# Transformer encoder layer with two-kind attention and product-key expert retrieval

A Trainium2 kernel in raw Bass, and a series of changes to it. Each change is traced through the code, then its result is given.

The kernel normalizes eight 128-row tiles in the order `ORDER`, tiles 1 to 7 and then tile 0, writes each transposed into one of two 128-column halves of `nT`, computes keys and values from it, and spills all but tile 0 to `nt_d`. It then runs five groups of one or two tiles through queries, two kinds of attention, gating, output projection and top-k key retrieval. The expert rows of earlier tiles are processed in slots that `merge` places between the steps of a later group. Each engine has its own instruction stream. Matmul results for most stages go through four PSUM banks counted by `s_full` and `s_free`, and attention is ordered by its own counters such as `s_S`, `s_exp`, `s_T`, `s_pta` and `s_pv`.

## The inputs

The reference program's inputs, by name, type and shape:

~~~text
x: float32 [1, 1024, 1024]
g_mix: float32 [1, 1024]
w_in: float32 [1, 1024, 3584]
b_gate: float32 [1, 2048]
q_norm_g: float32 [1, 64]
k_norm_g: float32 [1, 64]
rel_bias: float32 [32, 8]
sink: float32 [1, 8]
w_branch_a: float32 [1, 512, 1024]
w_branch_b: float32 [1, 512, 1024]
w_out: float32 [1, 1024, 1024]
g_ffn: float32 [1, 1024]
peer_wq: float32 [1, 1024, 2048]
peer_subkeys: float32 [1, 8, 2, 128, 128]
peer_u: float32 [1, 16384, 1024]
peer_v: float32 [1, 16384, 1024]
g_final: float32 [1024]
~~~

## The kernel

This version passes the check below. Parts that the changes do not touch are left out, as marked.

~~~python
from contextlib import ExitStack
import numpy as np
import concourse.bass as bass
from concourse import mybir
F32 = mybir.dt.float32
U32 = mybir.dt.uint32
ALU = mybir.AluOpType
ACT = mybir.ActivationFunctionType
AX = mybir.AxisListType.X
P = 128
S = 1024
D = 1024
DK = D // P
NT = S // P
SIZES = [1, 2, 2, 2, 1]
GROUPS = len(SIZES)
FIRST = [sum(SIZES[:g]) for g in range(GROUPS)]
GT = max(SIZES)
GS = GT * P
LOOPED = SIZES[-1]
SLOTTED = NT - LOOPED
GROUP = [g for g in range(GROUPS) for _ in range(SIZES[g])]
HD = 64
NH = 8
NPAIR = 4
NKEYS = 128
TOPK = 16
SL = NH * TOPK
NEXP = NKEYS * NKEYS
EPS = 1e-6
SCALE = HD ** -0.5
NEG = -1e30
LOW = -3.0e38
WC = 256
NW = 3
NU = 5
NV = 5
ND = 4
RING = 16
SLU = [len(range(i, SL, NU)) for i in range(NU)]
SLV = [len(range(i, SL, NV)) for i in range(NV)]
Q_OFF, KA_OFF, QB_OFF, KB_OFF, GA_OFF, GB_OFF = 0, 512, 768, 1280, 1536, 2560
ORDER = list(range(SIZES[0], NT)) + list(range(SIZES[0]))
LAG = 20
ON_PE = [n % 8 in (0, 3, 6) for n in range(SL)]
ON_PE_LOOP = [True] * SL
def host_tables():
# ... lines 48 to 63 left out
    hot[32, ~inside] = 1
    return {"ident": np.eye(P, dtype=f), "rope": rope, "hot": hot,
            "iota": np.broadcast_to(np.arange(16, dtype=f), (P, 16)).copy()}
def weight_chunks():
    out = [("k1",), ("k2",)]
    for g in range(GROUPS):
        out += [("q", g, 0), ("q", g, 1), ("qb", g, 0), ("qb", g, 1)]
        for cp in range(4):
            out += [("ga", g, cp), ("gb", g, cp), ("pab", g, cp)]
        out += [("wo", g, oc) for oc in range(4)]
        out += [("wq", g, h) for h in range(NH)]
    return out
def product_keys():
    out = [("vec",)] + [("line", h) for h in range(NH)]
# ... lines 78 to 84 left out
    for g in range(GROUPS):
# ... lines 86 to 90 left out
        out += [("wo", g, oc, tt) for oc in range(4) for tt in range(SIZES[g])]
        out += [("xt", g, tt, b) for tt in range(SIZES[g]) for b in range(2)]
        out += [("sk", g, b) for b in range(4)]
        for i in range(2 * NH + 1):
            if i < 2 * NH:
                out.append(("wq", g, i))
            if i >= 1:
                out.append(("sc", g, i - 1))
    return out
def front_steps(g):
    n = SIZES[g]
    out = [("q", 4.0)] * (2 * n) + [("qb", 1.7 * n)] * NPAIR + [("qt", 1.0)] * NPAIR
    out += [("scores a", 4.0)] * (2 * n * NH) + [("scores b", 2.5)] * (2 * n * NH) + [("end", 1.5)] * 2
    out += [("gate", 1.7 * n), ("branch", 0.9 * n)] * (2 * DK) + [("wo", 3.4)] * (4 * n) + [("norm", 4.0)] * (n + 1) + [("sk", 2.0)]
    out += [("first key", 1.7)] * n + ([("key", 1.9)] * (2 * n) + [("pair", 2.3)] * n) * NH
    out += [("expert", 4.5)] * (4 * n)
    return out
def slots_after(g):
    steps = front_steps(g)
    whole, total = sum(c for _, c in steps), SIZES[g - 1] * SL + (LAG + 1 if g == GROUPS - 1 else 0)
    out, done, spent = [], 0, 0.0
    for _, c in steps:
        spent += c
        out.append(int(total * spent / whole + 1e-9) - done)
        done += out[-1]
    return out
def merge(g, front, experts):
    for n, _ in zip(slots_after(g) if g else [0] * len(front_steps(g)), front):
        for _ in range(n):
            next(experts)
    for _ in front:
        raise AssertionError("more front steps than front_steps says")
    if g == GROUPS - 1:
        for _ in experts:
            raise AssertionError("more slots than slots_after says")
def encoder_kernel(nc, x, g_mix, w_in, b_gate, q_norm_g, k_norm_g, rel_bias, sink, w_branch_a, w_branch_b,
                   w_out, g_ffn, peer_wq, peer_subkeys, peer_u, peer_v, g_final,
                   ident_d, rope_d, hot_d, iota_d, out):
    line_d = nc.dram_tensor("line_scratch", (NH, P, 4 * P), F32)
    nt_d = nc.dram_tensor("nt_scratch", (P, DK, S), F32)
    h_d = nc.dram_tensor("h_scratch", (S, D), F32)
    xn_d = nc.dram_tensor("xn_scratch", (S, D), F32)
# ... lines 133 to 138 left out
    outr = out[0].rearrange("(t p) d -> t p d", p=P)
    h_r = h_d.ap().rearrange("(t p) d -> t p d", p=P)
    xn_r = xn_d.ap().rearrange("(t p) d -> t p d", p=P)
    u_tab, v_tab = peer_u[0], peer_v[0]
    CH = {c: n for n, c in enumerate(weight_chunks())}
    keys = product_keys()
    BANKS = [0, 1, 4, 5]
    SLOT = {}
    for n, k in enumerate(keys):
        SLOT[k] = (n % 4, n // 4)
    with ExitStack() as ctx:
        def sb(name, shape, dt=F32):
            return ctx.enter_context(nc.sbuf_tensor(name, shape, dt))
        def sem(name):
            return ctx.enter_context(nc.semaphore(name))
        ps = ctx.enter_context(nc.psum_tensor("ps", [P, 8, 512], F32))
# ... lines 155 to 221 left out
        skr = mixT[:, 4:8, :].rearrange("p k n -> p (k n)").rearrange("p (h n) -> p h n", n=P)
        hg = oT[:, :, :].rearrange("p k n -> p (k n)").rearrange("p (t d) -> p t d", t=GT)
        gfin = sb("gfin", [P, D])
        acc = ps[:, 6:8, :].rearrange("p b n -> p (b n)")
        s_const = sem("s_const")
        s_rbs = sem("s_rbs")
# ... lines 228 to 239 left out
        s_ntl = sem("s_ntl")
        s_vab = sem("s_vab")
        s_uc = sem("s_uc")
        s_hms = sem("s_hms")
        s_hrt = sem("s_hrt")
        s_kr = sem("s_kr")
        s_qr = sem("s_qr")
        s_S = sem("s_S")
        s_stt = sem("s_stt")
        s_mx = sem("s_mx")
        s_exp = sem("s_exp")
        s_T = sem("s_T")
        s_pta = sem("s_pta")
        s_pv = sem("s_pv")
        s_on = sem("s_on")
        s_ot = sem("s_ot")
        s_oT = sem("s_oT")
        s_hx = sem("s_hx")
        s_gf = sem("s_gf")
        s_hs = [sem(f"s_hs{i}") for i in range(2)]
        s_xn = sem("s_xn")
        s_skl = sem("s_skl")
        s_cidx = sem("s_cidx")
        s_gsh = sem("s_gsh")
        s_gex = sem("s_gex")
        s_dve = sem("s_dve")
        s_mixd = sem("s_mixd")
        s_spill = [sem(f"s_spill{i}") for i in range(GT)]
        s_xc = [sem(f"s_xc{i}") for i in range(2)]
        s_hc = [sem(f"s_hc{i}") for i in range(2)]
# ... lines 270 to 290 left out
        NCONST = 10
        WLOADS = {"pab": 2, "qb": 4}
        CHUNKS = weight_chunks()
        LAST_USE = {}
        for c in CHUNKS:
            if c[0] in ("k1", "k2"):
                LAST_USE[c] = ("kv", NT - 1)
            elif c[0] == "q":
                LAST_USE[c] = c + (SIZES[c[1]] - 1,)
            elif c[0] == "qb":
                LAST_USE[c] = ("qb", c[1], 2 * c[2] + 1)
            elif c[0] in ("ga", "gb", "pab"):
                LAST_USE[c] = ("pb" if c[0] == "pab" else c[0], c[1], 2 * c[2] + 1)
            elif c[0] == "wo":
                LAST_USE[c] = c + (SIZES[c[1]] - 1,)
            else:
# ... lines 307 to 310 left out
            w_count[c] = tot[n % NW]
        def weights(c):
            return wbuf[:, CH[c] % NW]
        def bank(key):
            return ps[:, BANKS[SLOT[key][0]], :]
        def wait_full(eng, key):
            b, u = SLOT[key]
            eng.wait_ge(s_full[b], u + 1)
        def freed(ins, key):
            return ins.then_inc(s_free[SLOT[key][0]], 1)
        def xtile(p):
            return ubuf[p][:] if p < NU else vbuf[p - NU][:]
        def norm_slot(p):
            return (p - (NT - SIZES[0])) % GT
        def attention_steps(g):
            a, count = 2 * NH * FIRST[g], [NH * FIRST[g]] * 2
            for kind in range(2):
                for tt in range(SIZES[g]):
                    for n8 in range(NH):
                        yield a, kind, tt, n8 // 2, n8 % 2, count[kind], g
                        a += 1
                        count[kind] += 1
        def window(T):
            return max(T - 1, 0), min(T + 1, NT - 1)
        LAST_QT = {g: ("qt", g, NPAIR - 1) for g in range(GROUPS)}
        def wait_free(eng, *ks):
            for b in range(4):
                uses = [SLOT[k][1] for k in ks if SLOT[k][0] == b]
                if uses:
                    eng.wait_ge(s_free[b], max(uses) + 1)
        def queries_of(g):
            return [("q", g, c, tt) for c in range(2) for tt in range(SIZES[g])]
        def users(t, n, ring):
            if n >= ring:
                return t, n - ring
            return (t - 1, SL - 1 - (SL - 1 - n) % ring) if type(t) is not int or t else None
        def added(t, n, on_pe):
            pat = [x == on_pe for x in ON_PE]
            if type(t) is int and t < NT - LOOPED:
                return t * sum(pat) + sum(pat[:n + 1]) + RING
            loop = [x == on_pe for x in ON_PE_LOOP]
            return (NT - LOOPED) * sum(pat) + sum(loop[:n + 1]) + RING + (t - (NT - LOOPED)) * sum(loop)
        @block.sync
        def _(sp):
# ... lines 355 to 366 left out
            def load_weights(c):
# ... lines 368 to 371 left out
                if c[0] == "k1":
                    sp.dma_start(dst, win[:, :, KA_OFF:KA_OFF + WC]).then_inc(done, 16)
                elif c[0] == "k2":
                    sp.dma_start(dst, win[:, :, KB_OFF:KB_OFF + WC]).then_inc(done, 16)
                elif c[0] == "q":
                    sp.dma_start(dst, win[:, :, Q_OFF + c[2] * WC:Q_OFF + (c[2] + 1) * WC]).then_inc(done, 16)
                elif c[0] == "qb":
                    for jj in range(2):
                        for half in range(2):
                            o = QB_OFF + (half * 4 + 2 * c[2] + jj) * HD
                            sp.dma_start(dst[:, :, (2 * jj + half) * HD:(2 * jj + half + 1) * HD],
                                         win[:, :, o:o + HD]).then_inc(done, 16)
                elif c[0] in ("ga", "gb"):
                    o = (GA_OFF if c[0] == "ga" else GB_OFF) + c[2] * WC
                    sp.dma_start(dst, win[:, :, o:o + WC]).then_inc(done, 16)
                elif c[0] == "pab":
                    sp.dma_start(dst[:, 0:4, :], wpa[:, :, c[2] * WC:(c[2] + 1) * WC]).then_inc(done, 16)
                    sp.dma_start(dst[:, 4:8, :], wpb[:, :, c[2] * WC:(c[2] + 1) * WC]).then_inc(done, 16)
                elif c[0] == "wo":
                    sp.dma_start(dst, wout[:, :, c[2] * WC:(c[2] + 1) * WC]).then_inc(done, 16)
                else:
                    sp.dma_start(dst, wqd[:, :, c[2] * WC:(c[2] + 1) * WC]).then_inc(done, 16)
            load_weights(("k1",))
            load_weights(("k2",))
            sp.dma_start(gfin[:], g_final.partition_broadcast(P)).then_inc(s_gfin, 16)
            load_weights(("q", 0, 0))
            for h in range(NH):
                wait_free(sp, ("line", h))
                sp.dma_start(line_d.ap()[h], line[:, h % 2, :]).then_inc(s_line[h % 2], 16)
            for p in range(2, NT + 2):
                q = p - 2
                if q < NT - SIZES[0]:
                    T = ORDER[q]
                    wait_free(sp, ("nt", q, 0), ("nt", q, 1))
                    b = norm_slot(q)
                    sp.dma_start(nt_d.ap()[:, :, T * P:(T + 1) * P], nT[:, :, b * P:(b + 1) * P]).then_inc(s_spill[b], 16)
            def load_bias(g):
                for h in range(NH):
                    if h == 0:
                        sp.wait_ge(s_line[0], 16 * NH // 2)
                        sp.wait_ge(s_line[1], 16 * NH // 2)
                        wait_full(sp, ("line", NH - 1))
                        if g:
                            sp.wait_ge(s_cidx, FIRST[g])
                    sp.dma_start(bias[:, h, :], bass.AP(line_d, h * P * 4 * P + P - 1, [[4 * P - 1, P], [1, 3 * P]])).then_inc(s_bias, 16)
            def store_normed(g, tt):
                sp.wait_ge(s_xn, FIRST[g] + tt + 1)
                b = (FIRST[g] + tt) % 2
                sp.dma_start(h_r[FIRST[g] + tt], hg[:, tt, :]).then_inc(s_hs[b], 16)
                sp.dma_start(xn_r[FIRST[g] + tt], xt[:, b, :]).then_inc(s_hs[b], 16)
            def front(g):
                n = SIZES[g]
                ahead = [CH[("q", g, 0)] + NW if g else NW]
                def loads(upto):
                    while ahead[0] <= CH[upto] + NW and ahead[0] < len(CHUNKS):
                        load_weights(CHUNKS[ahead[0]])
                        ahead[0] += 1
# ... lines 429 to 441 left out
                for c in range(DK):
                    for _ in range(3):
                        yield
                    if c % 2:
                        if c == DK - 1:
                            wait_full(sp, ("pb", g, DK - 1))
                            for tt in range(n):
                                sp.dma_start(hg[:, tt, :], xr[FIRST[g] + tt]).then_inc(s_hx, 16)
                            sp.wait_ge(s_mixd, DK * (g + 1))
                            sp.wait_ge(s_oT, 2 * FIRST[g] + 2 * n)
                            sp.dma_start(gffn, g_ffn[0].partition_broadcast(P)).then_inc(s_gf, 16)
                            if g + 1 < GROUPS:
                                f, m = FIRST[g + 1], SIZES[g + 1]
                                for i in range(GT):
                                    sp.wait_ge(s_spill[i], 16 * sum(norm_slot(q) == i for q in range(NT - SIZES[0])))
                                sp.dma_start(nT[:, :, 0:m * P], nt_d.ap()[:, :, f * P:(f + m) * P]).then_inc(s_ntl, 16)
                        loads(("pab", g, c // 2))
                    yield
                for oc in range(4):
                    for tt in range(n):
                        if tt == n - 1:
                            loads(("wo", g, oc))
                        yield
                for tt in range(n):
                    store_normed(g, tt)
                    if tt == 0:
                        sp.dma_start(skr, peer_subkeys[0].rearrange("h c n e -> n (h c) e")).then_inc(s_skl, 16)
# ... lines 469 to 471 left out
                for i in range(2 * NH + 1):
                    if i % 2:
                        loads(("wq", g, i // 2))
                    for _ in range(n * (2 if i and i % 2 == 0 else 1)):
                        yield
                for _ in range(4 * n):
                    yield
            def load_expert_tile(t):
                b = t % 2
                sp.wait_ge(s_hs[b], 32 * (t // 2 + 1))
                sp.dma_start(xcur[:, b, :], xn_r[t]).then_inc(s_xc[b], 16)
                sp.dma_start(hcur[:, b, :], h_r[t]).then_inc(s_hc[b], 16)
            def store_expert_tile(t):
                sp.wait_ge(s_y, t + 1)
                sp.dma_start(outr[t], hcur[:, t % 2, :]).then_inc(s_out[t % 2], 16)
                sp.wait_ge(s_out[t % 2], 16 * (t // 2 + 1))
            def experts():
# ... lines 489 to 491 left out
                for m in range(SLOTTED * SL + LAG + 1):
                    t, r = divmod(m - LAG - 8 - SL, SL)
                    if r == 0 and 0 <= t < SLOTTED - 1:
                        store_expert_tile(t)
                    for t in load_at.get(m, []):
# ... lines 497 to 509 left out
            with sp.Fori(0, LOOPED) as t:
                sp.dma_start(xcur[:, 0, :], xn_d.ap()[bass.ds((t + t0) * P, P), :]).then_inc(s_xl, 16)
                sp.dma_start(hcur[:, 0, :], h_d.ap()[bass.ds((t + t0) * P, P), :]).then_inc(s_hl, 16)
                sp.wait_ge(s_y, t + t0 + 1)
                sp.nop(nofuse=True)
# ... lines 515 to 518 left out
        def _(pe):
            def claim(key):
                b, u = SLOT[key]
                if u:
                    pe.wait_ge(s_free[b], u)
                return bank(key)
            def full(ins, key):
                ins.then_inc(s_full[SLOT[key][0]], 1)
            def have(c):
                pe.wait_ge(s_w[CH[c] % NW], w_count[c])
                return weights(c)
            pe.wait_ge(s_const, 16 * NCONST)
            o = claim(("vec",))
            full(pe.transpose(o[:, 0:24], vrow[:], ident[0:24, 0:24]), ("vec",))
            pe.wait_ge(s_rbb, 1)
            for h in range(NH):
                o = claim(("line", h))
                full(pe.matmul(o, rbb[:, h, :], hot, start=True, stop=True), ("line", h))
            def norm_t(p):
                pe.wait_ge(s_xs, p + 1)
                for b in range(2):
                    o = claim(("nt", p, b))
                    for q in range(4):
                        ins = pe.transpose(o[:, q * P:(q + 1) * P], xtile(p)[:, (4 * b + q) * P:(4 * b + q + 1) * P], ident[:])
                    full(ins, ("nt", p, b))
            def kv(p):
                tl = norm_slot(p)
                w1, w2 = have(("k1",)), have(("k2",))
                wait_free(pe, ("nt", p, 0), ("nt", p, 1))
                o = claim(("kv", p))
                nt = nT[:, :, tl * P:(tl + 1) * P]
                for k in range(DK):
                    pe.matmul(o[:, 0:256], nt[:, k, :], w1[:, k, :], start=k == 0, stop=k == DK - 1)
                for k in range(DK):
                    pe.matmul(o[:, 256:384], nt[:, k, :], w2[:, k, P:2 * P], start=k == 0, stop=k == DK - 1)
                for k in range(DK):
                    ins = pe.matmul(o[:, 384:512], w2[:, k, 0:P], nt[:, k, :], start=k == 0, stop=k == DK - 1)
                full(ins, ("kv", p))
            def key_t(p):
                pe.wait_ge(s_kr, p + 1)
                o = claim(("kt", p))
                full(pe.transpose(o[:, 0:P], kr[:, p % 2, :], ident[:]), ("kt", p))
# ... lines 561 to 567 left out
            def queries(g):
# ... lines 569 to 571 left out
                for c in range(2):
                    w = have(("q", g, c))
                    for tt in range(n):
                        o = claim(("q", g, c, tt))
                        for k in range(DK):
                            ins = pe.matmul(o[:, 0:WC], nT[:, k, tt * P:(tt + 1) * P], w[:, k, :], start=k == 0, stop=k == DK - 1)
                        full(ins, ("q", g, c, tt))
                        yield
                for j in range(NPAIR):
                    w = have(("qb", g, j // 2))
                    o = claim(("qb", g, j))
                    for k in range(DK):
                        ins = pe.matmul(o[:, 0:n * P], w[:, k, (j % 2) * P:(j % 2 + 1) * P], nT[:, k, 0:n * P], start=k == 0, stop=k == DK - 1)
                    full(ins, ("qb", g, j))
                    yield
# ... lines 587 to 593 left out
            def scores(a, kind, tt, j, half, n, g):
                T = FIRST[g] + tt
                hp = slice(64 * half, 64 * half + 64)
                q = qxT[hp, kind * NPAIR + j, tt * P:(tt + 1) * P]
                if kind == 0:
                    if tt == j == half == 0:
                        for b in range(4):
# ... lines 601 to 604 left out
                    for b in range(2):
                        ins = pe.matmul(ps[:, b, :], q, kaT[hp, b * 512:(b + 1) * 512], start=True, stop=True)
                else:
                    lo, hi = window(T)
                    if tt == 0 and j == 0:
                        pe.wait_ge(s_exp, a - half)
                    else:
                        pe.wait_ge(s_stt, n - 1)
                    ins = pe.matmul(ps[:, a % 2, 0:(hi - lo + 1) * P], q, kbT[hp, lo * P:(hi + 1) * P], start=True, stop=True)
                ins.then_inc(s_S, 1)
            def prob_t(a, kind, tt, j, half, n, g):
                T = FIRST[g] + tt
                pe.wait_ge(s_exp, a + 1)
                if a:
                    pe.wait_ge(s_pta, a)
                if kind == 0:
                    for b in range(8):
                        ins = pe.transpose(ps[:, 2 + b // 4, (b % 4) * P:(b % 4 + 1) * P], pb[:, a % 2, b * P:(b + 1) * P], ident[:])
                else:
                    lo, hi = window(T)
                    for b in range(hi - lo + 1):
                        ins = pe.transpose(ps[:, 2, b * P:(b + 1) * P], pb[:, a % 2, b * P:(b + 1) * P], ident[:])
                ins.then_inc(s_T, 1)
            def values(a, kind, tt, j, half, n, g):
                T = FIRST[g] + tt
                tile = a // NH
                pe.wait_ge(s_pta, a + 1)
                if a:
                    pe.wait_ge(s_on, a)
                if n % NH == 0 and tile >= 2:
                    pe.wait_ge(s_oT, tile - 1)
                lo, hi = (0, NT - 1) if kind == 0 else window(T)
                for b in range(lo, hi + 1):
                    ins = pe.matmul(ps[:, 4 + tile % 2, (n % NH) * HD:(n % NH + 1) * HD], pt[:, (b - lo) * P:(b - lo + 1) * P],
                                    vab[:, b, kind * P + half * HD:kind * P + (half + 1) * HD], start=b == lo, stop=b == hi)
                ins.then_inc(s_pv, 1)
            def out_t(tile):
                pe.wait_ge(s_on, NH * (tile + 1))
                for q in range(4):
                    ins = pe.transpose(ps[:, 4 + tile % 2, q * P:(q + 1) * P], otok[:, tile % 2, q * P:(q + 1) * P], ident[:])
                ins.then_inc(s_ot, 1)
            def attention(g):
                steps = list(attention_steps(g))
                wait_free(pe, *[(k, g, j) for k in ("qt", "qb") for j in range(NPAIR)])
                wait_free(pe, *[(k, p) for k in ("kt", "kv") for p in range(NT)])
                for i in range(len(steps) + 1):
                    if i < len(steps):
                        scores(*steps[i])
                    yield
                    if i:
                        prob_t(*steps[i - 1])
                    if i > 1 and (i - 1) % NH == 0:
                        out_t(steps[i - 1][0] // NH - 1)
                    if i:
                        values(*steps[i - 1])
                    if i == len(steps):
                        out_t(steps[-1][0] // NH)
                    yield
# ... lines 663 to 681 left out
            def project_out(g):
                pe.wait_ge(s_mixd, DK * (g + 1))
                for oc in range(4):
                    w = have(("wo", g, oc))
                    for tt in range(SIZES[g]):
                        o = claim(("wo", g, oc, tt))
                        for k in range(DK):
                            ins = pe.matmul(o[:, 0:WC], mixT[:, k, tt * P:(tt + 1) * P], w[:, k, :], start=k == 0, stop=k == DK - 1)
                        full(ins, ("wo", g, oc, tt))
                        yield
# ... lines 692 to 729 left out
            def front(g):
                for stage in (queries, attention, gating, project_out, retrieve):
                    yield from stage(g)
            def add_row(t, n, pattern, first):
                i = sum(pattern[:n])
                pe.wait_ge(s_diag, added(t, n, True))
                pe.nop(nofuse=True)
                pe.wait_ge(s_v_row[n % NV], t * 16 * SLV[n % NV] + 16 * (n // NV + 1))
                for j in range(2):
                    ins = pe.matmul(acc[:, j * 512:(j + 1) * 512], diag[i % ND][:], vbuf[n % NV][:, j * 512:(j + 1) * 512],
                                    start=first, stop=False, skip_group_check=True)
                ins.then_inc(s_vp, 1)
            def experts():
                for m in range(SLOTTED * SL + LAG + 1):
                    v = m - LAG
                    if 0 <= v < SLOTTED * SL and ON_PE[v % SL]:
                        t, n = v // SL, v % SL
                        first = not any(ON_PE[:n])
                        if first:
                            pe.wait_ge(s_yq, t + 1)
                        add_row(t, n, ON_PE, first)
                    yield
# ... lines 752 to 762 left out
        def _(act):
            for p in range(NT):
                act.wait_ge(s_x[p], 16)
                if p:
                    act.wait_ge(s_ssq, p)
                act.activation(pt, xtile(p), ACT.Square, accum_out=st[:, p:p + 1]).then_inc(s_ssq, 1)
            act.wait_ge(s_msq, 1)
            act.activation(st[:, 16:24], st[:, 8:16], ACT.Sqrt).then_inc(s_rt, 1)
# ... lines 771 to 775 left out
            def head_copies(n, src, width, key):
                b = n % 2
                if n >= 2:
                    act.wait_ge(s_kr, min(n - 1, NT))
                    if n - 1 > NT:
                        act.wait_ge(s_qr, n - 1 - NT)
                act.copy(uu[:, b, 0:width], src).then_inc(s_uc, 1)
                freed(act.activation(usq[:, b, 0:width], src, ACT.Square), key)
            def head_root(n, nh):
                act.wait_ge(s_hms, n + 1)
                act.activation(hst[:, 1, 0:nh], hst[:, 0, 0:nh], ACT.Sqrt).then_inc(s_hrt, 1)
            for p in range(NT + 2):
                if 1 <= p <= NT:
# ... lines 789 to 791 left out
                    o = bank(key)
                    act.copy(vab[:, T, :], o[:, 128:384]).then_inc(s_vab, 1)
                    act.copy(kbT[:, T * P:(T + 1) * P], o[:, 384:512]).then_inc(s_vab, 1)
                    head_copies(q, o[:, 0:P], P, key)
                    head_root(q, 2)
# ... lines 797 to 800 left out
            def queries(g):
# ... lines 802 to 808 left out
                for j in range(NPAIR):
                    key = ("qb", g, j)
                    wait_full(act, key)
                    freed(act.copy(qxT[:, NPAIR + j, 0:w], bank(key)[:, 0:w]), key)
                    yield
                for j in range(NPAIR):
                    key = ("qt", g, j)
                    wait_full(act, key)
                    freed(act.copy(qxT[:, j, 0:w], bank(key)[:, 0:w]), key)
                    yield
            def exps(a, kind, tt, j, half, n, g):
                T = FIRST[g] + tt
                act.wait_ge(s_mx, a + 1)
                if a - 2 * NH * FIRST[g] >= 2:
                    act.wait_ge(s_T, a - 1)
                neg, rs = st[:, 24 + a % 4:25 + a % 4], st[:, 28 + a % 4:29 + a % 4]
                if kind == 0:
                    act.activation(pb[:, a % 2, :], ps[:, 0:2, :].rearrange("p b n -> p (b n)"), ACT.Exp, bias=neg, scale=SCALE,
                                   accum_out=rs).then_inc(s_exp, 1)
                else:
                    lo, hi = window(T)
                    w = (hi - lo + 1) * P
                    h = half * 4 + j
                    act.activation(st[:, 32 + a % 4:33 + a % 4], sinkb[:, h:h + 1], ACT.Exp, bias=neg)
                    act.activation(pb[:, a % 2, 0:w], pb[:, a % 2, 0:w], ACT.Exp, bias=neg, accum_out=rs).then_inc(s_exp, 1)
            def prob_copy(a, kind, tt, j, half, n, g):
                act.wait_ge(s_T, a + 1)
                if a:
                    act.wait_ge(s_pv, a)
                if kind == 0:
                    act.copy(pt, ps[:, 2:4, :].rearrange("p b n -> p (b n)")).then_inc(s_pta, 1)
                else:
                    lo, hi = window(FIRST[g] + tt)
                    w = (hi - lo + 1) * P
                    act.copy(pt[:, 0:w], ps[:, 2, 0:w]).then_inc(s_pta, 1)
            def out_copy(a, kind, tt, j, half, n, g):
                tile = a // NH
                act.wait_ge(s_ot, tile + 1)
                act.copy(oT[:, kind * 4:kind * 4 + 4, tt * P:(tt + 1) * P],
                         ps[:, 4 + tile % 2, :].rearrange("p (k n) -> p k n", k=4)).then_inc(s_oT, 1)
            def attention(g):
                steps = list(attention_steps(g))
                for i in range(len(steps) + 1):
                    if i < len(steps):
                        exps(*steps[i])
                    yield
                    if i:
                        prob_copy(*steps[i - 1])
                    if i > 1 and (i - 1) % NH == 0:
                        out_copy(*steps[i - 2])
                    if i == len(steps):
                        out_copy(*steps[-1])
                    yield
# ... lines 862 to 872 left out
            def residual(g):
                for _ in range(4 * SIZES[g]):
                    yield
# ... lines 876 to 888 left out
            def xn_copy(g, tt):
                for b in range(2):
                    key = ("xt", g, tt, b)
                    wait_full(act, key)
                    freed(act.copy(qxT[:, 4 * b:4 * b + 4, tt * P:(tt + 1) * P], bank(key).rearrange("p (k n) -> p k n", k=4)), key)
# ... lines 894 to 916 left out
            def front(g):
                for stage in (queries, attention, gating, residual, ffn_norm, retrieve):
                    yield from stage(g)
            def gelu(t, h):
                act.wait_ge(s_dot, t * SL + (h + 1) * TOPK + RING)
                act.activation(ga16[:, h % 2, :], a16[:, h % 2, :], ACT.Gelu).then_inc(s_gelu, 1)
            def diagonal(t, n, pattern):
                i, h = sum(pattern[:n]), n // TOPK
                if n % TOPK == 0 or not any(pattern[h * TOPK:n]):
                    act.wait_ge(s_w16, t * NH + h + 1)
                act.wait_ge(s_vp, added(t, n, True) - ND)
                act.activation(diag[i % ND][:], ident[:], ACT.Copy, scale=w16[:, h % 2, n % TOPK:n % TOPK + 1]).then_inc(s_diag, 1)
            def final_norm(t, b):
                act.wait_ge(s_yd, 2 * t + 1)
                act.activation(acc, hcur[:, b, :], ACT.Square, accum_out=st[:, 40:41]).then_inc(s_ysq, 1)
                act.wait_ge(s_yd, 2 * t + 2)
                act.activation(st[:, 42:43], st[:, 41:42], ACT.Sqrt).then_inc(s_ysq, 1)
# ... lines 934 to 959 left out
        def _(dve):
            chain = [0]
            def link(ins):
                chain[0] += 1
                ins.then_inc(s_dve, 1)
                dve.wait_ge(s_dve, chain[0])
# ... lines 966 to 971 left out
            def inverse_root(p, col_s, col_m, col_r, out_col):
                dve.wait_ge(s_ssq, p + 1)
                dve.tensor_scalar(st[:, col_m:col_m + 1], st[:, col_s:col_s + 1], 1.0 / D, EPS, ALU.mult, ALU.add).then_inc(s_msq, 1)
                dve.wait_ge(s_rt, p - NT + 2)
                link(dve.reciprocal(st[:, out_col:out_col + 1], st[:, col_r:col_r + 1]))
            dve.wait_ge(s_ssq, NT)
            dve.tensor_scalar(st[:, 8:16], st[:, 0:8], 1.0 / D, EPS, ALU.mult, ALU.add).then_inc(s_msq, 1)
            dve.wait_ge(s_rt, 1)
            link(dve.reciprocal(rinv[:], st[:, 16:24]))
            def norm_head(p):
                dve.tensor_scalar(xtile(p), xtile(p), rinv[:, p:p + 1], None, ALU.mult).then_inc(s_xs, 1)
            def norm_tail(p):
                tl = norm_slot(p)
                for b in range(2):
                    key = ("nt", p, b)
                    wait_full(dve, key)
                    if p >= GT:
                        wait_full(dve, ("kv", p - GT))
                        dve.wait_ge(s_spill[tl], 16 * (p // GT))
                    freed(dve.tensor_tensor(nT[:, 4 * b:4 * b + 4, tl * P:(tl + 1) * P], bank(key).rearrange("p (k n) -> p k n", k=4),
                                            vcol[:, 4 * b:4 * b + 4].unsqueeze(2).to_broadcast([P, 4, P]), ALU.mult), key)
            def norm_rotate(n, key, nh, gain, T, dst, done):
                b, w = n % 2, nh * HD
                wait_free(dve, key)
                u3 = uu[:, b, 0:w].rearrange("p (h e) -> p h e", e=HD)
                link(dve.tensor_reduce(hst[:, 2, 0:nh], usq[:, b, 0:w].rearrange("p (h e) -> p h e", e=HD), AX, ALU.add))
                dve.tensor_scalar(hst[:, 0, 0:nh], hst[:, 2, 0:nh], 1.0 / HD, EPS, ALU.mult, ALU.add).then_inc(s_hms, 1)
                dve.wait_ge(s_hrt, n + 1)
                link(dve.reciprocal(hst[:, 2, 0:nh], hst[:, 1, 0:nh]))
                link(dve.tensor_tensor(u3, u3, hst[:, 2, 0:nh].unsqueeze(2).to_broadcast([P, nh, HD]), ALU.mult))
                link(dve.tensor_tensor(u3, u3, gqk[:, gain, :].unsqueeze(1).to_broadcast([P, nh, HD]), ALU.mult))
                cosr, sinr = rope[:, T, 0, :], rope[:, T, 1, :]
                t13 = t1[:, 0:w].rearrange("p (h e) -> p h e", e=HD)
                link(dve.tensor_tensor(t13, u3, cosr.unsqueeze(1).to_broadcast([P, nh, HD]), ALU.mult))
                uq = uu[:, b, 0:w].rearrange("p (h q a e) -> p h q a e", q=2, a=2, e=16)
                tq = t2[:, 0:w].rearrange("p (h q a e) -> p h q a e", q=2, a=2, e=16)
                sq = sinr.rearrange("p (q a e) -> p q a e", q=2, a=2)
                for a in range(2):
                    link(dve.tensor_tensor(tq[:, :, :, a, :], uq[:, :, :, 1 - a, :],
                                           sq[:, :, a, :].unsqueeze(1).to_broadcast([P, nh, 2, 16]), ALU.mult))
                dve.tensor_tensor(dst, t13, t2[:, 0:w].rearrange("p (h e) -> p h e", e=HD), ALU.add).then_inc(done, 1)
                dve.wait_ge(done, n + 1 if done is s_kr else n + 1 - NT)
# ... lines 1014 to 1024 left out
            def queries(g):
                for i, key in enumerate(queries_of(g)):
                    _, _, c, tt = key
                    norm_rotate(NT + 2 * FIRST[g] + i, key, 4, 0, FIRST[g] + tt, qtok[:, tt, :, c, :], s_qr)
                    yield
                for _ in range(2 * NPAIR):
                    yield
            def maxes(a, kind, tt, j, half, n, g):
                T = FIRST[g] + tt
                dve.wait_ge(s_S, a + 1)
                neg, mx = st[:, 24 + a % 4:25 + a % 4], st[:, 45:46]
                if kind == 0:
                    link(dve.tensor_reduce(mx, ps[:, 0:2, :].rearrange("p b n -> p (b n)"), AX, ALU.max))
                    dve.tensor_scalar(neg, mx, -SCALE, None, ALU.mult).then_inc(s_mx, 1)
                else:
# ... lines 1040 to 1043 left out
                    if n == NH * FIRST[g]:
                        dve.wait_ge(s_bias, 16 * NH * (g + 1))
                    dve.wait_ge(s_T, a - 1)
                    dve.scalar_tensor_tensor(out=pb[:, a % 2, 0:w], in0=ps[:, a % 2, 0:w], scalar=SCALE, in1=bias[:, h, b0:b0 + w],
                                             op0=ALU.mult, op1=ALU.add).then_inc(s_stt, 1)
                    dve.wait_ge(s_stt, n + 1)
                    link(dve.tensor_reduce(mx, pb[:, a % 2, 0:w], AX, ALU.max))
                    dve.tensor_scalar(neg, mx, sinkb[:, h:h + 1], -1.0, ALU.max, ALU.mult).then_inc(s_mx, 1)
            def outputs(a, kind, tt, j, half, n, g):
                h = half * 4 + j
                tile = a // NH
                rs, es = st[:, 28 + a % 4:29 + a % 4], st[:, 32 + a % 4:33 + a % 4]
                dve.wait_ge(s_exp, a + 1)
                if kind:
                    link(dve.tensor_tensor(rs, rs, es, ALU.add))
                link(dve.reciprocal(st[:, 46:47], rs))
                dve.wait_ge(s_pv, a + 1)
                if tile >= 2:
                    dve.wait_ge(s_ot, tile - 1)
                dve.tensor_scalar(otok[:, tile % 2, h * HD:(h + 1) * HD], ps[:, 4 + tile % 2, (n % NH) * HD:(n % NH + 1) * HD],
                                  st[:, 46:47], None, ALU.mult).then_inc(s_on, 1)
            def attention(g):
                steps = list(attention_steps(g))
                for i in range(len(steps) + 1):
                    if i < len(steps):
                        maxes(*steps[i])
                    yield
                    if i:
                        outputs(*steps[i - 1])
                    yield
# ... lines 1074 to 1090 left out
            def residual(g):
                n = SIZES[g]
                dve.wait_ge(s_hx, 16 * (FIRST[g] + n))
                for oc in range(4):
                    for tt in range(n):
                        key = ("wo", g, oc, tt)
                        wait_full(dve, key)
                        hh = hg[:, tt, oc * WC:(oc + 1) * WC]
                        freed(dve.tensor_tensor(hh, bank(key)[:, 0:WC], hh, ALU.add), key)
                        yield
            def ffn_norm(g):
                n = SIZES[g]
                dve.wait_ge(s_gf, 16 * (g + 1))
                for tt in range(n):
                    T = FIRST[g] + tt
# ... lines 1106 to 1138 left out
            def pick(dst, which, c, tt):
                link(dve.tensor_tensor(onehot, c.unsqueeze(2).to_broadcast([P, SL, 16]),
                                       iota[:].unsqueeze(1).to_broadcast([P, SL, 16]), ALU.is_equal))
                o4 = onehot.rearrange("p (h s) a -> p h s a", h=NH)
                i4 = ind1[:, tt, which::2, :].unsqueeze(2).to_broadcast([P, NH, TOPK, 16])
                link(dve.tensor_tensor(o4, o4, i4, ALU.mult))
                link(dve.tensor_reduce(dst, onehot, AX, ALU.add))
            def experts_of(g, tt):
                T = FIRST[g] + tt
# ... lines 1148 to 1181 left out
            def front(g):
                for stage in (queries, attention, gating, residual, ffn_norm, retrieve):
                    yield from stage(g)
            def dot(t, n, b):
                dve.wait_ge(s_u_row[n % NU], t * 16 * SLU[n % NU] + 16 * (n // NU + 1))
                k = n % TOPK
                dve.tensor_tensor_reduce(ubuf[n % NU][:], ubuf[n % NU][:], xcur[:, b, :], 1.0, 0.0, ALU.mult, ALU.add,
                                         a16[:, n // TOPK % 2, k:k + 1]).then_inc(s_dot, 1)
            def slot_weights(t, h):
                dve.wait_ge(s_gelu, t * NH + h + 1)
                dve.tensor_tensor(w16[:, h % 2, :], gates[:, t, h * TOPK:(h + 1) * TOPK], ga16[:, h % 2, :], ALU.mult).then_inc(s_w16, 1)
            def add_row(t, n, b, before):
                dve.wait_ge(s_v_row[n % NV], t * 16 * SLV[n % NV] + 16 * (n // NV + 1))
                dve.wait_ge(s_vd, added(t, n, False) - 1)
                if n % TOPK == 0 or before:
                    dve.wait_ge(s_w16, t * NH + n // TOPK + 1)
                h = hcur[:, b, :]
                dve.scalar_tensor_tensor(out=h, in0=vbuf[n % NV][:], scalar=w16[:, n // TOPK % 2, n % TOPK:n % TOPK + 1], in1=h,
                                         op0=ALU.mult, op1=ALU.add).then_inc(s_vd, 1)
# ... lines 1201 to 1256 left out
        def _(pool):
            def gather(kind, t, n, indices):
                rows, table, ring, landed = (ubuf, u_tab, NU, s_u_row) if kind == "u" else (vbuf, v_tab, NV, s_v_row)
                user = users(t, n, ring)
# ... lines 1261 to 1293 left out
def gather_order():
    for n in range(TOPK):
        yield "u", n
    for n in range(SL):
        if n + TOPK < SL:
            yield "u", n + TOPK
        yield "v", n
_INS = ['x', 'g_mix', 'w_in', 'b_gate', 'q_norm_g', 'k_norm_g', 'rel_bias', 'sink', 'w_branch_a', 'w_branch_b',
        'w_out', 'g_ffn', 'peer_wq', 'peer_subkeys', 'peer_u', 'peer_v', 'g_final']
def kernel(**inputs):
# ... lines 1304 to 1310 left out
    for name in _INS + list(tables):
        a = _np.ascontiguousarray(inputs[name] if name in inputs else tables[name])
        arrays[f"in_{name}_dram"] = a
        args.append(nc.dram_tensor(f"in_{name}_dram", a.shape, _mybir.dt.from_np(a.dtype), kind="ExternalInput").ap())
    args.append(nc.dram_tensor("out_0_dram", (1, S, D), _mybir.dt.float32, kind="ExternalOutput").ap())
# ... lines 1316 to 1319 left out
~~~

## The check

Each version is built for the chip and then run in the instruction-level simulator with its race detector on. The run must end, and the outputs must be finite and agree with the reference within bounds. A version can fail by a data race (a PSUM bank conflict among them), a semaphore race, a deadlock, NaN or inf, wrong values, a read of memory that it has not written, or a refusal by the build. The simulator fills memory that was never written with NaN and refuses most reads of bytes that still belong to an earlier tile.

## Change 1, to the kernel above

~~~diff
--- before.py
+++ after.py
@@ -453,7 +453,7 @@
                             if g + 1 < GROUPS:
                                 f, m = FIRST[g + 1], SIZES[g + 1]
                                 for i in range(GT):
-                                    sp.wait_ge(s_spill[i], 16 * sum(norm_slot(q) == i for q in range(NT - SIZES[0])))
+                                    sp.wait_ge(s_spill[i], 16 * len(range(i, NT - SIZES[0], GT)))
                                 sp.dma_start(nT[:, :, 0:m * P], nt_d.ap()[:, :, f * P:(f + m) * P]).then_inc(s_ntl, 16)
                         loads(("pab", g, c // 2))
                     yield
@@ -542,7 +542,7 @@
                         ins = pe.transpose(o[:, q * P:(q + 1) * P], xtile(p)[:, (4 * b + q) * P:(4 * b + q + 1) * P], ident[:])
                     full(ins, ("nt", p, b))
             def kv(p):
-                tl = norm_slot(p)
+                tl = p % GT
                 w1, w2 = have(("k1",)), have(("k2",))
                 wait_free(pe, ("nt", p, 0), ("nt", p, 1))
                 o = claim(("kv", p))
~~~

The spill waits in `front` now count `len(range(i, NT - SIZES[0], GT))` per slot, and `kv` takes its columns of `nT` from `p % GT` instead of `norm_slot(p)`. Two things are to be checked: whether each `s_spill[i]` is incremented often enough to reach the value `front` waits for, and whether `kv` reads the columns of `nT` that `norm_tail` wrote for the same `p`.

The sync queue still spills with `b = norm_slot(q)`, which is (q - 7) % 2. Positions 1, 3 and 5 bring `s_spill[0]` to 48, and 0, 2, 4 and 6 bring `s_spill[1]` to 64. The new expression gives 4 for slot 0, so `front` waits for 64 on a semaphore that stops at 48. That wait can never pass, but it stands in group 0's `front`, behind `wait_full(sp, ("pb", g, DK - 1))`, after all eight positions have been normalized.

`norm_tail` still puts position 0 in columns 128 to 255 of `nT` and position 1 in columns 0 to 127. `kv(0)` now reads columns 0 to 127. It waits for the frees of `("nt", 0, 0)` and `("nt", 0, 1)`, which are writes of the other half.

`norm_tail(1)` skips the `if p >= GT:` block and waits only for its own transposes. For later p the guard names kv(p - 2), while kv(p - 1) now reads the half being overwritten. The vector engine's write of `nT` is unordered against the matmuls of `kv(0)`, a data race met before the spill wait.

Verdict: it fails with a data race.

Result: the version failed with a data race.

~~~text
RaceCondition: Single-core race (core 0)
WRITE(nT) without proper synchronization with prior op READ(nT) which is PE instruction #26, but this WRITE is only synchronized with PE instructions through #21.
Prior Instruction I-670 :  PE Matmult wait:S[s_free1]>=3 out=[dt.float32@ps_set+512:[[4096, 128], [1, 256]]] in=[dt.float32@wbuf_set:[[6144, 128], [1, 256]], dt.float32@nT_set:[[2048, 128], [1, 128]]] start_tensor_calc=True stop_tensor_calc=False tile_size=(128, 128) tile_position=(0, 0) 
Current Instruction I-11964 : DVE TensorTensor wait:S[s_full3]>=3 out=[dt.float32@nT_set:[[2048, 128], [256, 4], [1, 128]]] in=[dt.float32@ps_set+2560:[[4096, 128], [1, 512]], dt.float32@vcol_set:[[24, 128], [1, 4], [0, 128]]] op=AluOpType.mult  update:S[s_free3]++1
~~~

## Change 2, to the kernel above

~~~diff
--- before.py
+++ after.py
@@ -981,7 +981,7 @@
             def norm_head(p):
                 dve.tensor_scalar(xtile(p), xtile(p), rinv[:, p:p + 1], None, ALU.mult).then_inc(s_xs, 1)
             def norm_tail(p):
-                tl = norm_slot(p)
+                tl = p % GT
                 for b in range(2):
                     key = ("nt", p, b)
                     wait_full(dve, key)
~~~

In `norm_tail`, the half of `nT` that receives normalized tile `p`, and the `s_spill` semaphore waited on, are now chosen by `p % GT` instead of `norm_slot(p)`. Two things are to be checked: whether `kv`, the spill to `nt_d` and `queries(0)` read the half written for their tile, and whether `s_spill[tl]` counts the spills that read the half about to be overwritten.

`norm_slot(p)` is (p - 7) % 2, the opposite of `p % GT` for every p. `norm_tail(0)` now writes columns 0 to 127 of `nT` and `norm_tail(1)` writes columns 128 to 255. `kv(0)` still takes `tl = norm_slot(p)` = 1 and reads columns 128 to 255. For `nT` it waits for position 0's frees, not position 1's, and `norm_tail(1)` skips `if p >= GT:` and waits only for its own transposes. The matmul read and the vector write of the same columns have no semaphore between them, which is a data race.

`s_spill[1]` counts the spills of q = 0, 2, 4 and 6, which read half 1. At odd p, `norm_tail` overwrites that half after waiting for `16 * (p // GT)`, one spill short each time: no wait at p = 1, 48 at p = 7. This second fault has a DMA as reader; the matmul is likely met first.

`queries(0)`, reading columns 0 to 127 where position 6 lies, comes later still.

Verdict: it fails with a data race.

Result: the version failed with a data race.

~~~text
RaceCondition: Single-core race (core 0)
WRITE(nT) without proper synchronization with prior op READ(nT) which is PE instruction #26, but this WRITE is only synchronized with PE instructions through #21.
Prior Instruction I-670 :  PE Matmult wait:S[s_free1]>=3 out=[dt.float32@ps_set+512:[[4096, 128], [1, 256]]] in=[dt.float32@wbuf_set:[[6144, 128], [1, 256]], dt.float32@nT_set+128:[[2048, 128], [1, 128]]] start_tensor_calc=True stop_tensor_calc=False tile_size=(128, 128) tile_position=(0, 0) 
Current Instruction I-11964 : DVE TensorTensor wait:S[s_full3]>=3 out=[dt.float32@nT_set+128:[[2048, 128], [256, 4], [1, 128]]] in=[dt.float32@ps_set+2560:[[4096, 128], [1, 512]], dt.float32@vcol_set:[[24, 128], [1, 4], [0, 128]]] op=AluOpType.mult  update:S[s_free3]++1
~~~

## Change 3, to the kernel above

~~~diff
--- before.py
+++ after.py
@@ -100,7 +100,7 @@
 def front_steps(g):
     n = SIZES[g]
     out = [("q", 4.0)] * (2 * n) + [("qb", 1.7 * n)] * NPAIR + [("qt", 1.0)] * NPAIR
-    out += [("scores a", 4.0)] * (2 * n * NH) + [("scores b", 2.5)] * (2 * n * NH) + [("end", 1.5)] * 2
+    out += [("scores a", 2.4)] * (2 * n * NH) + [("scores b", 1.3)] * (2 * n * NH) + [("end", 1.5)] * 2
     out += [("gate", 1.7 * n), ("branch", 0.9 * n)] * (2 * DK) + [("wo", 3.4)] * (4 * n) + [("norm", 4.0)] * (n + 1) + [("sk", 2.0)]
     out += [("first key", 1.7)] * n + ([("key", 1.9)] * (2 * n) + [("pair", 2.3)] * n) * NH
     out += [("expert", 4.5)] * (4 * n)
@@ -249,6 +249,7 @@
         s_mx = sem("s_mx")
         s_exp = sem("s_exp")
         s_T = sem("s_T")
+        s_ptd = sem("s_ptd")
         s_pta = sem("s_pta")
         s_pv = sem("s_pv")
         s_on = sem("s_on")
@@ -320,8 +321,6 @@
             return ins.then_inc(s_free[SLOT[key][0]], 1)
         def xtile(p):
             return ubuf[p][:] if p < NU else vbuf[p - NU][:]
-        def norm_slot(p):
-            return (p - (NT - SIZES[0])) % GT
         def attention_steps(g):
             a, count = 2 * NH * FIRST[g], [NH * FIRST[g]] * 2
             for kind in range(2):
@@ -403,8 +402,7 @@
                 if q < NT - SIZES[0]:
                     T = ORDER[q]
                     wait_free(sp, ("nt", q, 0), ("nt", q, 1))
-                    b = norm_slot(q)
-                    sp.dma_start(nt_d.ap()[:, :, T * P:(T + 1) * P], nT[:, :, b * P:(b + 1) * P]).then_inc(s_spill[b], 16)
+                    sp.dma_start(nt_d.ap()[:, :, T * P:(T + 1) * P], nT[:, :, q % GT * P:(q % GT + 1) * P]).then_inc(s_spill[q % GT], 16)
             def load_bias(g):
                 for h in range(NH):
                     if h == 0:
@@ -453,7 +451,7 @@
                             if g + 1 < GROUPS:
                                 f, m = FIRST[g + 1], SIZES[g + 1]
                                 for i in range(GT):
-                                    sp.wait_ge(s_spill[i], 16 * sum(norm_slot(q) == i for q in range(NT - SIZES[0])))
+                                    sp.wait_ge(s_spill[i], 16 * len(range(i, NT - SIZES[0], GT)))
                                 sp.dma_start(nT[:, :, 0:m * P], nt_d.ap()[:, :, f * P:(f + m) * P]).then_inc(s_ntl, 16)
                         loads(("pab", g, c // 2))
                     yield
@@ -542,7 +540,7 @@
                         ins = pe.transpose(o[:, q * P:(q + 1) * P], xtile(p)[:, (4 * b + q) * P:(4 * b + q + 1) * P], ident[:])
                     full(ins, ("nt", p, b))
             def kv(p):
-                tl = norm_slot(p)
+                tl = p % GT
                 w1, w2 = have(("k1",)), have(("k2",))
                 wait_free(pe, ("nt", p, 0), ("nt", p, 1))
                 o = claim(("kv", p))
@@ -617,6 +615,10 @@
                 pe.wait_ge(s_exp, a + 1)
                 if a:
                     pe.wait_ge(s_pta, a)
+                if n and kind == 0:
+                    pe.wait_ge(s_ptd, n)
+                elif kind:
+                    pe.wait_ge(s_ptd, (FIRST[g] + SIZES[g]) * NH)
                 if kind == 0:
                     for b in range(8):
                         ins = pe.transpose(ps[:, 2 + b // 4, (b % 4) * P:(b % 4 + 1) * P], pb[:, a % 2, b * P:(b + 1) * P], ident[:])
@@ -629,6 +631,8 @@
                 T = FIRST[g] + tt
                 tile = a // NH
                 pe.wait_ge(s_pta, a + 1)
+                if kind == 0:
+                    pe.wait_ge(s_ptd, n + 1)
                 if a:
                     pe.wait_ge(s_on, a)
                 if n % NH == 0 and tile >= 2:
@@ -836,7 +840,7 @@
                 if a:
                     act.wait_ge(s_pv, a)
                 if kind == 0:
-                    act.copy(pt, ps[:, 2:4, :].rearrange("p b n -> p (b n)")).then_inc(s_pta, 1)
+                    act.copy(pt[:, 512:1024], ps[:, 3, :]).then_inc(s_pta, 1)
                 else:
                     lo, hi = window(FIRST[g] + tt)
                     w = (hi - lo + 1) * P
@@ -981,13 +985,13 @@
             def norm_head(p):
                 dve.tensor_scalar(xtile(p), xtile(p), rinv[:, p:p + 1], None, ALU.mult).then_inc(s_xs, 1)
             def norm_tail(p):
-                tl = norm_slot(p)
+                tl = p % GT
                 for b in range(2):
                     key = ("nt", p, b)
                     wait_full(dve, key)
                     if p >= GT:
                         wait_full(dve, ("kv", p - GT))
-                        dve.wait_ge(s_spill[tl], 16 * (p // GT))
+                        dve.wait_ge(s_spill[p % GT], 16 * (p // GT))
                     freed(dve.tensor_tensor(nT[:, 4 * b:4 * b + 4, tl * P:(tl + 1) * P], bank(key).rearrange("p (k n) -> p k n", k=4),
                                             vcol[:, 4 * b:4 * b + 4].unsqueeze(2).to_broadcast([P, 4, P]), ALU.mult), key)
             def norm_rotate(n, key, nh, gain, T, dst, done):
@@ -1053,6 +1057,11 @@
                 h = half * 4 + j
                 tile = a // NH
                 rs, es = st[:, 28 + a % 4:29 + a % 4], st[:, 32 + a % 4:33 + a % 4]
+                if kind == 0:
+                    dve.wait_ge(s_T, a + 1)
+                    if a:
+                        dve.wait_ge(s_pv, a)
+                    dve.tensor_copy(pt[:, 0:512], ps[:, 2, :]).then_inc(s_ptd, 1)
                 dve.wait_ge(s_exp, a + 1)
                 if kind:
                     link(dve.tensor_tensor(rs, rs, es, ALU.add))
~~~

The change moves half of the kind-0 `pt` copy to the vector engine under a new semaphore `s_ptd`, replaces `norm_slot` by `p % GT`, and lowers two `front_steps` costs. Two things are to be checked: whether the `s_ptd` waits order every use of `pt[:, 0:512]` and `ps[:, 2, :]`, and whether `queries(0)` finds tile 0 in `nT[:, k, 0:P]`.

`s_ptd` rises by one per kind-0 step. The vector copy of step a waits for `s_T` at a + 1, when the transposes are in bank 2, and for `s_pv` at a, when the last reader of `pt` is done. `values` waits for n + 1 before reading. `prob_t` waits for n before rewriting the bank, or in kind 1 for `(FIRST[g] + SIZES[g]) * NH`, every kind-0 copy so far. The scalar engine's kind-1 copy waits for `s_pv` at a, behind `values` calls that waited for `s_ptd`. This place holds.

With `p % GT` in `norm_tail`, `kv` and the spills alike, `kv` and each spill read the half written for their position, and the counts agree: four spills of slot 0, three of slot 1.

`ORDER` puts tile 0 last, at p = 7, and 7 % 2 is 1, so tile 0 goes to columns 128 to 255. `queries(0)` has n = 1 and reads `nT[:, k, tt * P:(tt + 1) * P]` and `nT[:, k, 0:n * P]`, columns 0 to 127. Their last writer is `norm_tail(6)`, with tile `ORDER[6]` = 7. Rows 0 to 127 attend with queries made from rows 896 to 1023, so the output values are wrong.

Verdict: it gives wrong values.

Result: the version gave wrong values.

~~~text
output 0 (1, 1024, 1024): relative error 4.837e-01 (under 2e-2 is asked for); farthest at (0, 91, 504): 34.67761993408203 for -17.9516544342041
~~~

## Change 4, to the kernel above

~~~diff
--- before.py
+++ after.py
@@ -100,7 +100,7 @@
 def front_steps(g):
     n = SIZES[g]
     out = [("q", 4.0)] * (2 * n) + [("qb", 1.7 * n)] * NPAIR + [("qt", 1.0)] * NPAIR
-    out += [("scores a", 4.0)] * (2 * n * NH) + [("scores b", 2.5)] * (2 * n * NH) + [("end", 1.5)] * 2
+    out += [("scores a", 2.4)] * (2 * n * NH) + [("scores b", 1.3)] * (2 * n * NH) + [("end", 1.5)] * 2
     out += [("gate", 1.7 * n), ("branch", 0.9 * n)] * (2 * DK) + [("wo", 3.4)] * (4 * n) + [("norm", 4.0)] * (n + 1) + [("sk", 2.0)]
     out += [("first key", 1.7)] * n + ([("key", 1.9)] * (2 * n) + [("pair", 2.3)] * n) * NH
     out += [("expert", 4.5)] * (4 * n)
~~~

The change lowers the `front_steps` costs of the two score steps, which moves expert slots among the front steps in `merge`. Two things are to be checked: whether `slots_after` still hands out exactly the slots each `experts` generator yields, and whether under the new interleaving every engine's waits are met by increments that do not themselves depend on the waiting step.

`front_steps` keeps its number of entries; only two costs differ. At the last entry `spent` equals `whole` up to rounding, which the `1e-9` absorbs, so the parts add up to `total`: 128, 256, 256 and 256 + 21 for g = 1 to 4. The sum is 917, which is `SLOTTED * SL + LAG + 1` = 7 * 128 + 21, the range of `experts`. In g = 1 attention ends with 47 slots done where it had 61, and the other 81 follow, so neither assertion in `merge` fires.

`slots_after` depends on g alone, so a slot stands behind the same front step on each queue that is merged. Front waits count by a, n, g or key: `exps` needs `s_mx` from `maxes` of its own step, which needs `s_S` from `scores` of that step, and `values` needs `s_on` from an earlier step.

Slot waits count by t and n, as in `added(t, n, True)` and `t * NH + h + 1`. `s_dve` is raised and awaited on one queue in emission order. No target contains a cost, and each of these waits is met from the same or an earlier place in the order that the merged queues share, so moving slots closes no circle and drops no ordering.

Verdict: it passes the check.

Result: the version passed the check.
